# A change to a kernel

A Trainium2 kernel in Tile. Each change is traced through the code before it is run; then its result is given, and at the end why.

## The inputs

From the reference program:

~~~python
D_MODEL = 1024
BATCH = 1
SEQ = 256
DEPTH = 1
MEM_LEN = 256
DA_HEADS = 8
DA_DK = D_MODEL // (2 * DA_HEADS)
DA_DV = 2 * DA_DK
Q_BLOCK = 128
RET_HEADS = 4
RET_DV = D_MODEL // RET_HEADS
RET_DK = RET_DV // 2
RET_CHUNK = 128
MEM_HEADS = 4
MEM_DH = D_MODEL // MEM_HEADS
N_BRANCH = 3
BRANCH_W = D_MODEL
N_GROUPS = 4
EXPERTS_PER_GROUP = 4
N_EXPERTS = N_GROUPS * EXPERTS_PER_GROUP
EXPERT_TOPK = 2
D_FF_EXPERT = D_MODEL // 2
DEEPNORM_ALPHA = (2.0 * DEPTH) ** 0.25
DEEPNORM_BETA = (8.0 * DEPTH) ** -0.25
EPS = 1e-5
SPLIT_SIZES = (DA_HEADS * 2 * DA_DK, DA_HEADS * 2 * DA_DK, DA_HEADS * DA_DV,
               RET_HEADS * RET_DK, RET_HEADS * RET_DK, RET_HEADS * RET_DV, RET_HEADS * RET_DV,
               MEM_HEADS * MEM_DH, N_BRANCH * D_MODEL)
SPLIT_POINTS = tuple(int(v) for v in np.cumsum(SPLIT_SIZES)[:-1])
IN_WIDTH = int(sum(SPLIT_SIZES))
VALUE_SLOTS = (2, 5)
kernel_name = 'hybrid_diffattn_retention_memxattn_hmoe_deepnorm'
~~~

The reference program's inputs, by name, type and shape:

~~~text
x: float32 [1, 256, 1024]
mem: float32 [1, 256, 1024]
w_in: float32 [1, 1024, 10240]
b_gate: float32 [1, 3072]
w_mem_kv: float32 [1, 1024, 2048]
da_lambda: float32 [1, 4, 64]
da_norm_g: float32 [1, 128]
ret_gn_g: float32 [1, 1024]
ret_gn_b: float32 [1, 1024]
w_branch: float32 [1, 3, 1024, 1024]
w_o: float32 [1, 1024, 1024]
ln1_g: float32 [1, 1024]
ln1_b: float32 [1, 1024]
w_rg: float32 [1, 1024, 4]
b_rg: float32 [1, 4]
w_re: float32 [1, 1024, 16]
b_re: float32 [1, 16]
w1: float32 [1, 16, 1024, 512]
w3: float32 [1, 16, 1024, 512]
w2: float32 [1, 16, 512, 1024]
ln2_g: float32 [1, 1024]
ln2_b: float32 [1, 1024]
~~~

## The kernel

This version passes the check below.

~~~python
import math
from contextlib import ExitStack
import concourse.bass as bass
import concourse.tile as tile
from concourse import mybir
from concourse._compat import with_exitstack
from concourse.masks import make_identity
F32 = mybir.dt.float32
F32R = mybir.dt.float32r
I32 = mybir.dt.int32
AF = mybir.ActivationFunctionType
OP = mybir.AluOpType
AX = mybir.AxisListType
PSUM = bass.MemoryType.PSUM
T, D = 256, 1024
KC = D // 128
NT = T // 128
ALPHA = 2.0 ** 0.25
EPS = 1e-5
LAM0 = 0.2
DA_H, RET_H, MEM_H = 8, 4, 4
NE = 16
FF = 512
SLOTS = 64
BIG = 1e30
RAW_BUFS = 5
HL_BUFS = 5
FALLBACK = True
class Weights:
    def __init__(self, nc, pools, blocks):
        self.nc = nc
        self.raw_p, self.hl_p = pools
        self.halves = [h for b in blocks for h in b]
        self.n = 2 * len(self.halves)
        self.raw, self.hl = {}, {}
        self.loaded = 0
        self.ready = 0
    def load(self, upto):
        while self.loaded < min(upto, len(self.halves)):
            t = self.raw_p.tile([128, 4, 512], F32, name="raw")
            src = self.halves[self.loaded]
            dst = t if src.shape[1] == 4 else t.rearrange("p (a b) n -> p a (b n)", a=2)
            self.nc.sync.dma_start(dst, src)
            self.raw[self.loaded] = t
            self.loaded += 1
    def split(self, upto):
        nc = self.nc
        while self.ready < min(upto, self.n):
            j = self.ready
            r = self.raw[j // 2][:, 2 * (j % 2):2 * (j % 2) + 2, :]
            hi = self.hl_p.tile([128, 2, 512], F32R, name="hi")
            lo = self.hl_p.tile([128, 2, 512], F32R, name="lo")
            nc.scalar.copy(hi, r)
            nc.vector.tensor_sub(lo, r, hi)
            self.hl[j] = (hi, lo)
            self.ready += 1
            if j % 2 == 1:
                del self.raw[j // 2]
                self.load(j // 2 + 1 + RAW_BUFS)
def half_views(w):
    v = w.rearrange("(k p) n -> p k n", p=128)
    n = v.shape[1]
    return [v[:, i:i + 4, :] for i in range(0, n, 4)]
@with_exitstack
def tile_block(
    ctx: ExitStack,
    tc: tile.TileContext,
    xT: bass.AP,
    memT: bass.AP,
    x: bass.AP,
    w_in: bass.AP,
    w_mem_kv: bass.AP,
    cols: bass.AP,
    da_lambda: bass.AP,
    w_branch: bass.AP,
    w_o: bass.AP,
    ln: bass.AP,
    w_r: bass.AP,
    b_r: bass.AP,
    w1: bass.AP,
    w3: bass.AP,
    w2: bass.AP,
    out: bass.AP,
):
    nc = tc.nc
    ctx.enter_context(tc.manual_schedule())
    consts = ctx.enter_context(tc.tile_pool(name="consts", bufs=1))
    reg = ctx.enter_context(tc.tile_pool(name="reg", bufs=1))
    raw_p = ctx.enter_context(tc.tile_pool(name="rawp", bufs=RAW_BUFS))
    hl_p = ctx.enter_context(tc.tile_pool(name="hlp", bufs=HL_BUFS))
    work = ctx.enter_context(tc.tile_pool(name="work", bufs=2))
    tags = {"mp": ("wA", 3), "daz": ("wA", 3), "sig": ("wB", 3), "mpT": ("wB", 3), "daT": ("wC", 2), "dao": ("wC", 2),
            "daa": ("wD", 2)}
    def temp(shape, name, dt=F32):
        tag, bufs = tags[name]
        return work.tile(shape, dt, name=name, tag=tag, bufs=bufs)
    small = ctx.enter_context(tc.tile_pool(name="small", bufs=3))
    psum = ctx.enter_context(tc.tile_pool(name="psum", bufs=4, space=PSUM))
    def region(i, shape, dt=F32, name="r"):
        return reg.tile(shape, dt, name=f"{name}_{i}", tag=f"R{i}")
    def bank(tag, shape, bufs=4):
        t = psum.tile([128, 512], F32, name=tag, tag=tag, bufs=bufs)
        if shape is None:
            return t
        a, b = shape
        return t.rearrange("p (a b) -> p a b", a=a)
    win = w_in[0]
    wkv = w_mem_kv[0]
    wbr = w_branch[0]
    def block(w, c0):
        return half_views(w[:, c0:c0 + 512])
    names, blocks = [], []
    def add(kind, g, src, c0):
        names.append((kind, g))
        blocks.append(block(src, c0))
    for i in range(2):
        add("mk", i, wkv, 512 * i)
        add("mq", i, win, 6144 + 512 * i)
        add("mv", i, wkv, 1024 + 512 * i)
    for i in range(2):
        add("dq", i, win, 512 * i)
        add("dk", i, win, 1024 + 512 * i)
        add("dv", i, win, 2048 + 512 * i)
    add("rq", 0, win, 3072)
    add("rk", 0, win, 3584)
    for i in range(2):
        add("rv", i, win, 4096 + 512 * i)
    for n in (2, 0, 1):
        if n == 1:
            for i in range(2):
                add("rg", i, win, 5120 + 512 * i)
        for i in range(2):
            add(f"g{n}", i, win, 7168 + 1024 * n + 512 * i)
        for i in range(2):
            add(f"b{n}", i, wbr[n], 512 * i)
    wo_l = block(w_o[0], 0)
    wo_r = block(w_o[0], 512)
    blocks.append([wo_l[0], wo_r[0]])
    blocks.append([wo_l[1], wo_r[1]])
    n1 = 4 * len(blocks)
    def expert_blocks(e):
        a = half_views(w1[0, e])
        b = half_views(w3[0, e])
        v = w2[0, e].rearrange("(k p) n -> p k n", p=128)
        return a, b, [v[:, 0:2, :], v[:, 2:4, :]]
    ex = [expert_blocks(e) for e in range(NE)]
    blocks.append(ex[0][0])
    for e in range(NE):
        blocks.append(ex[e][1])
        if e + 1 < NE:
            blocks.append(ex[e + 1][0])
        blocks.append(ex[e][2])
    W = Weights(nc, (raw_p, hl_p), blocks)
    cols_t = consts.tile([128, 24 + 8 + 8 + 1], F32, name="cols_t")
    mraw = raw_p.tile([128, KC, T], F32, name="raw")
    nc.sync.dma_start(mraw, memT.rearrange("(k p) t -> p k t", p=128))
    W.load(1)
    xraw = raw_p.tile([128, KC, T], F32, name="raw")
    nc.sync.dma_start(xraw, xT.rearrange("(k p) t -> p k t", p=128))
    W.load(RAW_BUFS - 2)
    nc.scalar.dma_start(cols_t, cols)
    lam_t = temp([128, 4, 64], "daz")
    nc.scalar.dma_start(lam_t, bass.AP(tensor=da_lambda.tensor, offset=da_lambda.offset, ap=[[0, 128], [1, 256]]))
    br_t = consts.tile([128, 20], F32, name="br_t")
    nc.scalar.dma_start(br_t, bass.AP(tensor=b_r.tensor, offset=b_r.offset, ap=[[0, 128], [1, 20]]))
    def split_to(hi, lo, src, step):
        n = src.shape[1]
        for k in range(0, n, step):
            nc.scalar.copy(hi[:, k:k + step], src[:, k:k + step])
            nc.vector.tensor_sub(lo[:, k:k + step], src[:, k:k + step], hi[:, k:k + step])
    mh = region(2, [128, KC, T], F32R, "mh")
    ml = region(3, [128, KC, T], F32R, "ml")
    split_to(mh, ml, mraw, 2)
    xh = region(0, [128, KC, T], F32R, "xh")
    xl = region(1, [128, KC, T], F32R, "xl")
    ident = consts.tile([128, 128], F32, name="ident")
    make_identity(nc, ident)
    fold = consts.tile([128, 64], F32, name="fold")
    nc.gpsimd.tensor_add(fold, ident[:, 0:64], ident[:, 64:128])
    dist = consts.tile([128, 384], F32, name="dist")
    nc.gpsimd.iota(dist[:, 0:256], pattern=[[-1, 256]], base=128, channel_multiplier=1, allow_small_or_imprecise_dtypes=True)
    nc.gpsimd.affine_select(out=dist[:, 0:256], in_=dist[:, 0:256], pattern=[[-1, 256]], compare_op=OP.is_ge,
                            fill=BIG, base=128, channel_multiplier=1)
    nc.gpsimd.tensor_copy(dist[:, 256:384], dist[:, 128:256])
    rel = temp([128, 256], "daa")
    nc.gpsimd.iota(rel, pattern=[[1, 256]], base=0, channel_multiplier=-1, allow_small_or_imprecise_dtypes=True)
    nc.gpsimd.affine_select(out=rel, in_=rel, pattern=[[1, 256]], compare_op=OP.is_ge, fill=1e5, base=0,
                            channel_multiplier=-1)
    decay = consts.tile([128, RET_H, 256], F32, name="decay")
    for h in range(RET_H):
        nc.scalar.activation(decay[:, h, :], rel, AF.Exp, scale=math.log(1.0 - 2.0 ** (-5.0 - h)))
    before = consts.tile([128, 128], F32, name="before")
    nc.gpsimd.memset(before, 1.0)
    nc.gpsimd.affine_select(out=before, in_=before, pattern=[[1, 128]], compare_op=OP.is_gt, fill=0.0, base=0,
                            channel_multiplier=-1)
    ones = consts.tile([128, 128], F32, name="ones")
    nc.gpsimd.memset(ones, 1.0)
    mhalf = consts.tile([128, 2], F32, name="mhalf")
    nc.gpsimd.memset(mhalf, -0.5)
    slot1 = consts.tile([128, SLOTS], F32, name="slot1")
    nc.gpsimd.iota(slot1, pattern=[[1, SLOTS]], base=1, channel_multiplier=0, allow_small_or_imprecise_dtypes=True)
    lprod = temp([128, 2, 64], "daT")
    nc.vector.tensor_mul(lprod, lam_t[:, 0:4:2, :], lam_t[:, 1:4:2, :])
    lsum = small.tile([128, 2], F32, name="lsum", bufs=1)
    nc.vector.reduce_sum(lsum, lprod, axis=AX.X)
    lexp = small.tile([128, 2], F32, name="lexp", bufs=1)
    nc.scalar.activation(lexp, lsum, AF.Exp)
    neglam = consts.tile([128, 1], F32, name="neglam")
    nc.vector.tensor_sub(neglam, lexp[:, 1:2], lexp[:, 0:1])
    nc.vector.tensor_scalar(neglam, neglam, -LAM0, None, op0=OP.add)
    W.split(2)
    split_to(xh, xl, xraw, 2)
    del mraw, xraw
    W.load(RAW_BUFS)
    W.split(HL_BUFS)
    mm = {}
    def stationary(j, first, hi, lo, ah, al, k0):
        if first:
            mm[j // 4] = [bank("mm", (2, 256)) for _ in range(2)]
        for kk in range(2):
            k = k0 + kk
            for c in range(4):
                p = mm[j // 4][c // 2][:, c % 2, :]
                cs = slice(c * 128, c * 128 + 128)
                for i, (w, a) in enumerate(((hi, ah), (hi, al), (lo, ah))):
                    nc.tensor.matmul(p, w[:, kk, cs], a[:, k, :], start=(k == 0 and i == 0 and c % 2 == 0),
                                     stop=(k == KC - 1 and i == 2), skip_group_check=True)
    def moving(j, first, hi, lo, ah, al, k0):
        if first:
            mm[j // 4] = [bank("mm", None) for _ in range(2)]
        for kk in range(2):
            k = k0 + kk
            for t in range(NT):
                p = mm[j // 4][t]
                ts = slice(t * 128, t * 128 + 128)
                for i, (w, a) in enumerate(((hi, ah), (lo, ah), (hi, al))):
                    nc.tensor.matmul(p, a[:, k, ts], w[:, kk, :], start=(k == 0 and i == 0),
                                     stop=(k == KC - 1 and i == 2))
    R = {}
    R["mk"] = region(4, [128, KC, T], name="mk")
    R["mq"] = region(6, [128, KC, T], name="mq")
    R["mv"] = region(5, [128, NT, D], name="mv")
    def copy_out(dst, src, scale, eng):
        if eng == 0:
            nc.scalar.activation(dst, src, AF.Copy, scale=scale)
        elif scale == 1.0:
            nc.vector.tensor_copy(dst, src)
        else:
            nc.vector.tensor_scalar(dst, src, scale, None, op0=OP.mult)
    def evac_T(key, g, banks, scale):
        for i, p in enumerate(banks):
            c = 4 * g + 2 * i
            copy_out(R[key][:, c:c + 2, :], p, scale, i)
    def evac_rows(key, g, banks):
        for t, p in enumerate(banks):
            copy_out(R[key][:, t, 512 * g:512 * g + 512], p, 1.0, t)
    def evac(kind, g, banks):
        if kind in ("mk", "rq", "dk"):
            evac_T(kind, g, banks, 1.0)
        elif kind == "mq":
            evac_T(kind, g, banks, 256.0 ** -0.5)
        elif kind == "dq":
            evac_T(kind, g, banks, 64.0 ** -0.5)
        elif kind == "rk":
            evac_T(kind, g, banks, 128.0 ** -0.5)
        elif kind in ("mv", "dv", "rv"):
            evac_rows(kind, g, banks)
        elif kind == "rg":
            for i, p in enumerate(banks):
                c = 4 * g + 2 * i
                s = temp([128, 2, 256], "sig")
                nc.scalar.activation(s, p, AF.Sigmoid)
                nc.vector.tensor_mul(s, s, p)
                nc.vector.tensor_mul(R["yr"][:, c:c + 2, :], s, R["yr"][:, c:c + 2, :])
        elif kind[0] == "g":
            n = int(kind[1])
            if g == 0:
                R["gate"] = region(2, [128, KC, T], name="gate")
            for i in range(4):
                c = 4 * g + i
                nc.scalar.activation(R["gate"][:, c, :], banks[i // 2][:, i % 2, :], AF.Sigmoid,
                                     bias=cols_t[:, 8 * n + c:8 * n + c + 1])
        elif kind[0] == "b":
            n = int(kind[1])
            for i, p in enumerate(banks):
                c = slice(4 * g + 2 * i, 4 * g + 2 * i + 2)
                if n == 2:
                    nc.vector.tensor_mul(R["merged"][:, c, :], R["gate"][:, c, :], p)
                else:
                    s = temp([128, 2, 256], "sig")
                    nc.vector.tensor_mul(s, R["gate"][:, c, :], p)
                    nc.vector.tensor_add(R["merged"][:, c, :], R["merged"][:, c, :], s)
                if n == 1:
                    nc.scalar.copy(R["oh"][:, c, :], R["merged"][:, c, :])
                    nc.vector.tensor_sub(R["ol"][:, c, :], R["merged"][:, c, :], R["oh"][:, c, :])
    side = {}
    def at(slot, f, *a):
        side.setdefault(slot, []).append((f, a))
    def rsqrt_eps(dst, src, scale=1.0):
        nc.vector.tensor_scalar(dst, src, scale, EPS, op0=OP.mult, op1=OP.add)
        nc.gpsimd.tensor_tensor(dst, dst, mhalf[:, 0:dst.shape[1]], op=OP.pow)
    M = {}
    def mem_scores(h, t):
        if t == 0:
            M[h, "s"] = bank("sd", (2, 256))
        for i in range(2):
            nc.tensor.matmul(M[h, "s"][:, t, :], R["mq"][:, 2 * h + i, t * 128:t * 128 + 128],
                             R["mk"][:, 2 * h + i, :], start=(i == 0), stop=(i == 1))
    def mem_softmax(h):
        s = M.pop((h, "s"))
        st = small.tile([128, 4, 2], F32, name="mst")
        nc.vector.reduce_max(st[:, 0, :], s, axis=AX.X)
        nc.vector.tensor_scalar(st[:, 1, :], st[:, 0, :], -1.0, None, op0=OP.mult)
        p = temp([128, 2, 256], "mp")
        for t in range(NT):
            nc.scalar.activation(p[:, t, :], s[:, t, :], AF.Exp, bias=st[:, 1, t:t + 1], accum_out=st[:, 2, t:t + 1])
        nc.vector.reciprocal(st[:, 3, :], st[:, 2, :])
        for t in range(NT):
            nc.vector.tensor_scalar(p[:, t, :], p[:, t, :], st[:, 3, t:t + 1], None, op0=OP.mult)
        M[h, "p"] = p
    def mem_transpose(h):
        p = M.pop((h, "p"))
        b = bank("sd", (2, 256))
        for m in range(2):
            for t in range(NT):
                nc.tensor.transpose(b[:, m, t * 128:t * 128 + 128], p[:, t, m * 128:m * 128 + 128], ident)
        pT = temp([128, 2, 256], "mpT")
        nc.scalar.copy(pT, b)
        M[h, "pT"] = pT
    def mem_av(h, e):
        if e == 0:
            M[h, "y"] = bank("sd", (2, 256))
        for m in range(2):
            c = 256 * h + 128 * e
            nc.tensor.matmul(M[h, "y"][:, e, :], R["mv"][:, m, c:c + 128], M[h, "pT"][:, m, :],
                             start=(m == 0), stop=(m == 1))
        if e == 1:
            y = M.pop((h, "y"))
            if h == 0:
                R["ym"] = region(7, [128, KC, T], name="ym")
            nc.vector.tensor_copy(R["ym"][:, 2 * h:2 * h + 2, :], y)
    A = {}
    slopes = [2.0 ** (-8.0 * (h + 1.0) / DA_H) for h in range(DA_H)]
    def da_scores(h):
        s = [bank("sd", None) for _ in range(2)]
        for c in range(2):
            ps = slice(64 * c, 64 * c + 64)
            nc.tensor.matmul(s[c][:, 0:256], R["dq"][ps, h, 128:256], R["dk"][ps, h, :], start=True, stop=True)
        for c in range(2):
            ps = slice(64 * c, 64 * c + 64)
            nc.tensor.matmul(s[c][:, 256:384], R["dq"][ps, h, 0:128], R["dk"][ps, h, 0:128], start=True, stop=True)
        z = temp([128, 2, 384], "daz")
        for c in range(2):
            nc.vector.scalar_tensor_tensor(z[:, c, :], dist, -slopes[h], s[c][:, 0:384], op0=OP.mult, op1=OP.add)
        A[h, "z"] = z
    def da_softmax(h):
        z = A[h, "z"]
        st = small.tile([128, 4, 4], F32, name="dst")
        nc.vector.reduce_max(st[:, 0, 0:2], z[:, :, 0:256], axis=AX.X)
        nc.vector.reduce_max(st[:, 0, 2:4], z[:, :, 256:384], axis=AX.X)
        nc.vector.tensor_scalar(st[:, 1, :], st[:, 0, :], -1.0, None, op0=OP.mult)
        for i in range(4):
            ks = slice(0, 256) if i < 2 else slice(256, 384)
            nc.scalar.activation(z[:, i % 2, ks], z[:, i % 2, ks], AF.Exp, bias=st[:, 1, i:i + 1],
                                 accum_out=st[:, 2, i:i + 1])
        A[h, "st"] = st
    def da_combine(h):
        z, st = A.pop((h, "z")), A.pop((h, "st"))
        nc.vector.reciprocal(st[:, 3, :], st[:, 2, :])
        nc.vector.tensor_scalar(st[:, 0, 0:4:2], st[:, 3, 1:4:2], neglam, None, op0=OP.mult)
        a = temp([128, 384], "daa")
        for t, ks in ((0, slice(0, 256)), (1, slice(256, 384))):
            nc.vector.tensor_scalar(a[:, ks], z[:, 1, ks], st[:, 0, 2 * t:2 * t + 1], None, op0=OP.mult)
            nc.vector.scalar_tensor_tensor(a[:, ks], z[:, 0, ks], st[:, 3, 2 * t:2 * t + 1], a[:, ks],
                                           op0=OP.mult, op1=OP.add)
        A[h, "a"] = a
    def da_transpose(h):
        a = A.pop((h, "a"))
        b = bank("sd", None)
        for i in range(3):
            nc.tensor.transpose(b[:, i * 128:i * 128 + 128], a[:, i * 128:i * 128 + 128], ident)
        aT = temp([128, 384], "daT")
        nc.scalar.copy(aT, b[:, 0:384])
        A[h, "aT"] = aT
    def da_av(h):
        aT = A.pop((h, "aT"))
        vs = slice(128 * h, 128 * h + 128)
        b = bank("sd", None)
        nc.tensor.matmul(b[:, 0:128], aT[:, 256:384], R["dv"][:, 0, vs], start=True, stop=True)
        for m in range(2):
            nc.tensor.matmul(b[:, 128:256], aT[:, 128 * m:128 * m + 128], R["dv"][:, m, vs], start=(m == 0),
                             stop=(m == 1))
        st = small.tile([128, 2], F32, name="dss")
        o = temp([128, 2, 128], "dao")
        for t in range(NT):
            nc.scalar.activation(o[:, t, :], b[:, 128 * t:128 * t + 128], AF.Square, accum_out=st[:, t:t + 1])
        rs = small.tile([128, 2], F32, name="drs")
        rsqrt_eps(rs, st, 1.0 / 128)
        for t in range(NT):
            nc.vector.tensor_scalar(o[:, t, :], b[:, 128 * t:128 * t + 128], rs[:, t:t + 1], None, op0=OP.mult)
        A[h, "o"] = o
    def da_out(h):
        o = A.pop((h, "o"))
        b = bank("sd", None)
        for t in range(NT):
            nc.tensor.transpose(b[:, 128 * t:128 * t + 128], o[:, t, :], ident)
        if h == 0:
            R["yd"] = region(6, [128, KC, T], name="yd")
        nc.vector.tensor_scalar(R["yd"][:, h, :], b[:, 0:256], cols_t[:, 40:41], 1.0 - LAM0, op0=OP.mult, op1=OP.mult)
    G = {}
    def ret_scores(h):
        b = bank("sd", None)
        nc.tensor.matmul(b[:, 0:256], R["rk"][:, h, 0:128], R["rq"][:, h, :], start=True, stop=True)
        nc.tensor.matmul(b[:, 256:384], R["rk"][:, h, 128:256], R["rq"][:, h, 128:256], start=True, stop=True)
        s = temp([128, 384], "daa")
        nc.vector.tensor_mul(s[:, 0:256], b[:, 0:256], decay[:, h, :])
        nc.vector.tensor_mul(s[:, 256:384], b[:, 256:384], decay[:, h, 0:128])
        G[h, "s"] = s
    def ret_av(h):
        s = G.pop((h, "s"))
        vs = slice(256 * h, 256 * h + 256)
        b = bank("sd", (2, 256))
        nc.tensor.matmul(b[:, 0, :], s[:, 0:128], R["rv"][:, 0, vs], start=True, stop=True)
        nc.tensor.matmul(b[:, 1, :], s[:, 128:256], R["rv"][:, 0, vs], start=True, stop=False)
        nc.tensor.matmul(b[:, 1, :], s[:, 256:384], R["rv"][:, 1, vs], start=False, stop=True)
        o = temp([128, 2, 256], "mp")
        for t in range(NT):
            bs = small.tile([128, 6], F32, name="bns")
            mv = small.tile([128, 2], F32, name="bnm")
            rs = small.tile([128, 1], F32, name="bnr")
            nc.vector.bn_stats(bs, b[:, t, :])
            nc.vector.bn_aggr(mv, bs)
            rsqrt_eps(rs, mv[:, 1:2])
            nc.vector.tensor_scalar(o[:, t, :], b[:, t, :], mv[:, 0:1], rs, op0=OP.subtract, op1=OP.mult)
        G[h, "o"] = o
    def ret_out(h):
        o = G.pop((h, "o"))
        b = bank("sd", (2, 256))
        for e in range(2):
            for t in range(NT):
                nc.tensor.transpose(b[:, e, t * 128:t * 128 + 128], o[:, t, e * 128:e * 128 + 128], ident)
        if h == 0:
            R["yr"] = region(10, [128, KC, T], name="yr")
        for e in range(2):
            c = 2 * h + e
            nc.scalar.activation(R["yr"][:, c, :], b[:, e, :], AF.Identity, scale=cols_t[:, 24 + c:25 + c],
                                 bias=cols_t[:, 32 + c:33 + c])
    slot = {}
    for gi, (kind, g) in enumerate(names):
        slot[kind, g] = 4 * gi
    def done(kind, g):
        return slot[kind, g] + 4
    for h in range(MEM_H):
        s = done("mv", 0) + 4 * h if h < 2 else done("mv", 1) + 4 * (h - 2)
        at(s, mem_scores, h, 0)
        at(s + 1, mem_scores, h, 1)
        at(s + 1, mem_softmax, h)
        at(s + 4, mem_transpose, h)
        at(s + 6, mem_av, h, 0)
        at(s + 7, mem_av, h, 1)
    for h in range(DA_H):
        s = done("dv", 0) + 3 * h if h < 4 else done("dv", 1) + 3 * (h - 4)
        at(s, da_scores, h)
        at(s + 1, da_softmax, h)
        at(s + 2, da_combine, h)
        at(s + 4, da_transpose, h)
        at(s + 6, da_av, h)
        at(s + 9, da_out, h)
    for h in range(RET_H):
        s = done("rv", 1) + 2 + 3 * h
        at(s, ret_scores, h)
        at(s + 2, ret_av, h)
        at(s + 5, ret_out, h)
    def split_y(key):
        R["fh"] = region(8, [128, KC, T], F32R, name="fh")
        R["fl"] = region(9, [128, KC, T], F32R, name="fl")
        src = R[key]
        for k in range(0, KC, 2):
            nc.scalar.copy(R["fh"][:, k:k + 2, :], src[:, k:k + 2, :])
            nc.vector.tensor_sub(R["fl"][:, k:k + 2, :], src[:, k:k + 2, :], R["fh"][:, k:k + 2, :])
    def start_group(kind, g):
        if g:
            return
        if kind == "dq":
            R["dq"] = region(2, [128, KC, T], name="dq")
            R["dk"] = region(3, [128, KC, T], name="dk")
            R["dv"] = region(8, [128, NT, D], name="dv")
        elif kind == "rq":
            t = region(4, [128, KC, T], name="rqk")
            R["rq"], R["rk"] = t[:, 0:4, :], t[:, 4:8, :]
        elif kind == "rv":
            R["rv"] = region(5, [128, NT, D], name="rv")
        elif kind == "b2":
            R["merged"] = region(3, [128, KC, T], name="merged")
        elif kind == "b1":
            R["oh"] = region(0, [128, KC, T], F32R, "oh")
            R["ol"] = region(1, [128, KC, T], F32R, "ol")
    def pre_group(kind, g):
        if g:
            return
        if kind == "b2":
            split_y("ym")
        elif kind == "b0":
            split_y("yd")
        elif kind == "b1":
            split_y("yr")
    nproj = 4 * len(names)
    for j in range(nproj):
        kind, g = names[j // 4]
        first = j % 4 == 0
        if first:
            start_group(kind, g)
        hi, lo = W.hl[j]
        if kind[0] == "m" and kind != "mq":
            ah, al = mh, ml
        elif kind[0] == "b":
            ah, al = R["fh"], R["fl"]
        else:
            ah, al = xh, xl
        f = moving if kind in ("mv", "dv", "rv") else stationary
        f(j, first, hi, lo, ah, al, 2 * (j % 4))
        del W.hl[j]
        if j % 4 == 3:
            evac(kind, g, mm.pop(j // 4))
        W.split(j + 1 + HL_BUFS)
        for fn, a in side.pop(j, []):
            fn(*a)
        if j % 4 == 2 and j + 2 < nproj:
            pre_group(*names[j // 4 + 1])
    assert not side
    xt = []
    for t in range(NT):
        xt.append(reg.tile([128, D], F32, name=f"xt{t}", tag=f"R7{t}"))
        nc.scalar.dma_start(xt[t], x[0, t * 128:t * 128 + 128, :])
    ln1 = region(4, [128, 2, D], name="ln1")
    nc.scalar.dma_start(ln1, bass.AP(tensor=ln.tensor, offset=ln.offset, ap=[[0, 128], [1, 2 * D]]))
    wr_t = temp([128, KC, 20], "mpT")
    nc.scalar.dma_start(wr_t, w_r.rearrange("(k p) n -> p k n", p=128))
    z = [[bank("mm", None) for _ in range(2)] for _ in range(NT)]
    x1 = region(6, [128, NT, D], name="x1")
    x1h = region(8, [128, NT, D], F32R, "x1h")
    x1l = region(9, [128, NT, D], F32R, "x1l")
    x1T = region(2, [128, KC, T], name="x1T")
    L = small.tile([128, NT, 20], F32, name="L", bufs=1)
    def wo_mm(i, t):
        hi, lo = W.hl[nproj + i]
        hf = (i // 2) % 2
        for kk in range(2):
            k = 4 * (i // 4) + 2 * (i % 2) + kk
            ts = slice(t * 128, t * 128 + 128)
            for n, (w, a) in enumerate(((hi, R["oh"]), (lo, R["oh"]), (hi, R["ol"]))):
                nc.tensor.matmul(z[t][hf], a[:, k, ts], w[:, kk, :], start=(k == 0 and n == 0),
                                 stop=(k == KC - 1 and n == 2))
    def layer_norm(dst, src, gb):
        st = small.tile([128, 2, 6], F32, name="lnst")
        mv = small.tile([128, 2], F32, name="lnmv")
        rs = small.tile([128, 1], F32, name="lnrs")
        for h in range(2):
            nc.vector.bn_stats(st[:, h, :], src[:, 512 * h:512 * h + 512])
        nc.vector.bn_aggr(mv, st)
        rsqrt_eps(rs, mv[:, 1:2])
        for h in range(2):
            hs = slice(512 * h, 512 * h + 512)
            nc.vector.tensor_scalar(src[:, hs], src[:, hs], mv[:, 0:1], rs, op0=OP.subtract, op1=OP.mult)
            nc.vector.tensor_mul(src[:, hs], src[:, hs], gb[:, 0, hs])
            nc.vector.tensor_add(dst[:, hs], src[:, hs], gb[:, 1, hs])
    def ln1_tile(t):
        for h in range(2):
            hs = slice(512 * h, 512 * h + 512)
            nc.vector.scalar_tensor_tensor(xt[t][:, hs], xt[t][:, hs], ALPHA, z[t][h], op0=OP.mult, op1=OP.add)
        layer_norm(x1[:, t, :], xt[t], ln1)
        for h in range(2):
            hs = slice(512 * h, 512 * h + 512)
            nc.scalar.copy(x1h[:, t, hs], x1[:, t, hs])
    def logits_tile(t):
        for h in range(2):
            b = bank("sd", (4, 128))
            for i in range(4):
                k = 4 * h + i
                nc.tensor.transpose(b[:, i, :], x1[:, t, k * 128:k * 128 + 128], ident)
            nc.scalar.copy(x1T[:, 4 * h:4 * h + 4, t * 128:t * 128 + 128], b)
        b = bank("sd", None)
        for k in range(KC):
            nc.tensor.matmul(b[:, 0:20], x1T[:, k, t * 128:t * 128 + 128], wr_t[:, k, :], start=(k == 0),
                             stop=(k == KC - 1))
        nc.vector.tensor_add(L[:, t, :], b[:, 0:20], br_t)
        nc.vector.tensor_sub(x1l[:, t, :], x1[:, t, :], x1h[:, t, :])
    for i in range(4):
        for t in range(NT):
            wo_mm(i, t)
        del W.hl[nproj + i]
        W.split(nproj + i + 1 + HL_BUFS)
    for i in range(4, 8):
        wo_mm(i, 0)
    ln1_tile(0)
    for i in range(4, 8):
        wo_mm(i, 1)
    ln1_tile(1)
    logits_tile(0)
    logits_tile(1)
    for i in range(4, 8):
        del W.hl[nproj + i]
    W.split(nproj + 8 + HL_BUFS)
    n_done = [nproj + 8]
    def st_tile(shape, name):
        return small.tile(shape, F32, name=name, bufs=1)
    rank4 = st_tile([128, 4], "rank4")
    nc.gpsimd.iota(rank4, pattern=[[-1, 4]], base=4, channel_multiplier=0, allow_small_or_imprecise_dtypes=True)
    rank_b = rank4[:, None, :].to_broadcast([128, NT, 4])
    def first_max(v, mx, oh):
        nc.vector.reduce_max(mx, v, axis=AX.X)
        nc.vector.tensor_tensor(oh, v, mx[:, :, None].to_broadcast([128, NT, 4]), op=OP.is_equal)
        nc.vector.tensor_mul(oh, oh, rank_b)
        f = small.tile([128, NT], F32, name="fm")
        nc.vector.reduce_max(f, oh, axis=AX.X)
        nc.vector.tensor_tensor(oh, oh, f[:, :, None].to_broadcast([128, NT, 4]), op=OP.is_equal)
    gmax, goh = st_tile([128, NT], "gmax"), st_tile([128, NT, 4], "goh")
    first_max(L[:, :, 0:4], gmax, goh)
    gex, gsum = st_tile([128, NT, 4], "gex"), st_tile([128, NT], "gsum")
    nc.vector.tensor_sub(gex, L[:, :, 0:4], gmax[:, :, None].to_broadcast([128, NT, 4]))
    nc.scalar.activation(gex, gex, AF.Exp)
    esel = st_tile([128, NT, 4, 4], "esel")
    for t in range(NT):
        nc.vector.tensor_mul(esel[:, t], L[:, t, 4:20].rearrange("p (g e) -> p g e", g=4),
                             goh[:, t, :, None].to_broadcast([128, 4, 4]))
    sel = st_tile([128, NT, 4], "sel")
    nc.vector.reduce_sum(sel, esel.rearrange("p t g e -> p t e g"), axis=AX.X)
    m1, o1 = st_tile([128, NT], "m1"), st_tile([128, NT, 4], "o1")
    first_max(sel, m1, o1)
    sel2 = st_tile([128, NT, 4], "sel2")
    nc.vector.scalar_tensor_tensor(sel2, o1, -BIG, sel, op0=OP.mult, op1=OP.add)
    m2, o2 = st_tile([128, NT], "m2"), st_tile([128, NT, 4], "o2")
    first_max(sel2, m2, o2)
    o12 = st_tile([128, NT, 4], "o12")
    nc.vector.tensor_add(o12, o1, o2)
    Am = st_tile([128, NT, 4, 4], "Am")
    for t in range(NT):
        nc.vector.tensor_mul(Am[:, t], goh[:, t, :, None].to_broadcast([128, 4, 4]),
                             o12[:, t, None, :].to_broadcast([128, 4, 4]))
    Af = Am.rearrange("p t g e -> p t (g e)")
    pb = bank("sd", None)
    nc.tensor.matmul(pb[:, 0:16], before, Af[:, 0, :], start=True, stop=True)
    nc.tensor.matmul(pb[:, 16:32], ones, Af[:, 0, :], start=True, stop=False)
    nc.tensor.matmul(pb[:, 16:32], before, Af[:, 1, :], start=False, stop=True)
    nc.tensor.matmul(pb[:, 32:48], ones, Af[:, 0, :], start=True, stop=False)
    nc.tensor.matmul(pb[:, 32:48], ones, Af[:, 1, :], start=False, stop=True)
    place = consts.tile([128, NT, NE], F32, name="place")
    nc.vector.scalar_tensor_tensor(place, pb[:, 0:32].rearrange("p (t e) -> p t e", t=NT), 1.0, Af, op0=OP.add,
                                   op1=OP.mult)
    counts = consts.tile([128, NE + 1], I32, name="counts")
    cnt_f = st_tile([128, NE + 1], "cnt_f")
    nc.vector.tensor_copy(cnt_f[:, 0:NE], pb[:, 32:48])
    Cw = consts.tile([128, NT, NE], F32, name="Cw")
    def route_weights():
        nc.vector.reduce_max(cnt_f[:, NE:], cnt_f[:, 0:NE], axis=AX.X)
        nc.vector.tensor_copy(counts, cnt_f)
        nc.vector.reduce_sum(gsum, gex, axis=AX.X)
        d12 = st_tile([128, NT], "d12")
        nc.vector.tensor_sub(d12, m2, m1)
        nc.scalar.activation(d12, d12, AF.Exp)
        den = st_tile([128, NT], "den")
        nc.vector.scalar_tensor_tensor(den, d12, 1.0, gsum, op0=OP.add, op1=OP.mult)
        c1 = st_tile([128, NT], "c1")
        nc.vector.reciprocal(c1, den)
        c2 = st_tile([128, NT], "c2")
        nc.vector.tensor_mul(c2, c1, d12)
        for t in range(NT):
            nc.vector.tensor_scalar(o12[:, t], o1[:, t], c1[:, t:t + 1], None, op0=OP.mult)
            nc.vector.scalar_tensor_tensor(o12[:, t], o2[:, t], c2[:, t:t + 1], o12[:, t], op0=OP.mult, op1=OP.add)
            nc.vector.tensor_mul(Cw[:, t].rearrange("p (g e) -> p g e", g=4),
                                 goh[:, t, :, None].to_broadcast([128, 4, 4]),
                                 o12[:, t, None, :].to_broadcast([128, 4, 4]))
    B = {}
    sel_t = region(3, [128, 2, NT, 4, 2, SLOTS], F32R, "sel")
    def batch_select(key, entries):
        s = sel_t[:, key % 2]
        if entries[0][0] != entries[1][0]:
            e0 = entries[0][0]
            for t in range(NT):
                nc.vector.tensor_tensor(s[:, t, :, 0, :], slot1[:, None, :].to_broadcast([128, 4, SLOTS]),
                                        place[:, t, e0:e0 + 4, None].to_broadcast([128, 4, SLOTS]), op=OP.is_equal)
        else:
            for i, (e, base) in enumerate(entries):
                q = small.tile([128, NT], F32, name="plc")
                nc.vector.tensor_scalar(q, place[:, :, e], -float(base), None, op0=OP.add)
                nc.vector.tensor_tensor(s[:, :, i, 0, :], slot1[:, None, :].to_broadcast([128, NT, SLOTS]),
                                        q[:, :, None].to_broadcast([128, NT, SLOTS]), op=OP.is_equal)
        B[key, "S"] = s
    def batch_gather(key, i):
        if i == 0:
            a, b = (0, 1) if key % 2 == 0 and key < 4 else (4, 5)
            B[key, "xg"] = [region(r, [128, 4, 4, 2, SLOTS], F32R, "xg") for r in (a, b)]
        k0, part = 2 * (i // 2), i % 2
        src = x1l if part else x1h
        s = B[key, "S"]
        b = bank("sd", (2, 256))
        for kk in range(2):
            k = k0 + kk
            for t in range(NT):
                nc.tensor.matmul(b[:, kk, :], src[:, t, k * 128:k * 128 + 128], s[:, t, :, 0, :], start=(t == 0),
                                 stop=(t == 1))
        dst = B[key, "xg"][k0 // 4][:, k0 % 4:k0 % 4 + 2, :, part, :]
        v = b.rearrange("p k (e s) -> p k e s", e=4)
        if i % 2:
            nc.vector.tensor_copy(dst, v)
        else:
            nc.scalar.copy(dst, v)
    def batch_back(key, i, e):
        if i == 0:
            B[key, "ST"] = reg.tile([128, 4, T], F32R, name="ST", tag=f"R7{key % 2}")
            for t in range(NT):
                nc.gpsimd.tensor_copy(B[key, "S"][:, t, :, 1, :], B[key, "S"][:, t, :, 0, :])
        s = B[key, "S"].bitcast(F32).rearrange("p t e a s -> p t e (a s)")
        b = bank("sd", None)
        for t in range(NT):
            nc.tensor.transpose(b[:, t * 128:t * 128 + 128], s[:, t, i, :], ident)
        for t in range(NT):
            nc.tensor.matmul(b[:, 256:257], s[:, t, i, :], Cw[:, t, e:e + 1], start=(t == 0), stop=(t == 1))
        nc.scalar.copy(B[key, "ST"][:, i, :], b[:, 0:256])
        c = small.tile([128, 1], F32, name="cslot", bufs=8)
        nc.vector.tensor_copy(c, b[:, 256:257])
        B[key, "c", i] = c
    acc = []
    started = [False]
    E = {}
    def up(wq, j0, key, i, name, extra=None):
        p = bank("sd", None)
        for q in range(4):
            hi, lo = wq.hl[j0 + q]
            for kk in range(2):
                k = 2 * q + kk
                a = B[key, "xg"][k // 4][:, k % 4, i].rearrange("p a s -> p (a s)")
                for n, w in enumerate((hi, lo)):
                    nc.tensor.matmul(p, a, w[:, kk, :], start=(k == 0 and n == 0), stop=(k == KC - 1 and n == 1))
            del wq.hl[j0 + q]
            wq.split(j0 + q + 1 + HL_BUFS)
            if extra:
                extra(q)
        r = temp([128, 512], name)
        if name == "mp":
            nc.scalar.copy(r, p)
        else:
            nc.vector.tensor_copy(r, p)
        return r
    def fold_T(p, r, n):
        for f in range(4):
            nc.tensor.matmul(p[:, n, f * SLOTS:f * SLOTS + SLOTS], r[:, f * 128:f * 128 + 128], fold, start=True,
                             stop=True)
    def act_h(p):
        sh = temp([128, 256], "dao")
        nc.scalar.activation(sh, p[:, 0, :], AF.Silu)
        hm = temp([128, 4, SLOTS], "daa")
        nc.vector.tensor_mul(hm, sh.rearrange("p (f s) -> p f s", f=4), p[:, 1, :].rearrange("p (f s) -> p f s", f=4))
        hh = temp([128, 4, 2, SLOTS], "sig", F32R)
        nc.scalar.copy(hh[:, :, 0, :], hm)
        nc.vector.tensor_sub(hh[:, :, 1, :], hm, hh[:, :, 0, :])
        return hh
    def down(wq, j0, hh, c, extra=None):
        p = [bank("sd", None) for _ in range(2)]
        for q in range(4):
            hi, lo = wq.hl[j0 + q]
            for h in range(2):
                for n, w in enumerate((hi, lo)):
                    nc.tensor.matmul(p[h], hh[:, q].rearrange("p a s -> p (a s)"), w[:, h, :],
                                     start=(q == 0 and n == 0), stop=(q == 3 and n == 1))
            del wq.hl[j0 + q]
            wq.split(j0 + q + 1 + HL_BUFS)
            if extra:
                extra(q)
        y = reg.tile([128, 2, D], F32R, name="y", tag=("R2", "R10")[E.setdefault("ny", 0) % 2])
        E["ny"] += 1
        for h in range(2):
            hs = slice(512 * h, 512 * h + 512)
            nc.scalar.activation(y[:, 0, hs], p[h], AF.Copy, scale=c)
            nc.vector.scalar_tensor_tensor(y[:, 1, hs], p[h], c, y[:, 0, hs], op0=OP.mult, op1=OP.subtract)
        return y
    def scatter(y, st):
        if not acc:
            acc.extend([[bank("mm", None) for _ in range(2)] for _ in range(NT)])
        first = not started[0]
        started[0] = True
        for t in range(NT):
            for h in range(2):
                for n in range(2):
                    nc.tensor.matmul(acc[t][h], st[:, t * 128:t * 128 + 128], y[:, n, 512 * h:512 * h + 512],
                                     start=(first and n == 0), stop=True, skip_group_check=True)
    def prep(b):
        es = [(4 * b + i, 0) for i in range(4)]
        q = [lambda: batch_select(b, es)]
        for i in range(8):
            q.append(lambda i=i: batch_gather(b, i))
        for i in range(4):
            q.append(lambda i=i: batch_back(b, i, 4 * b + i))
        return q
    todo = prep(0)
    for f in todo[:9]:
        f()
    route_weights()
    todo = todo[9:]
    def piece(_):
        if todo:
            todo.pop(0)()
    j = n_done[0]
    h1 = up(W, j, 0, 0, "mp", piece)
    j += 4
    y_prev = None
    for e in range(NE):
        if e % 4 == 2 and e < 12:
            todo.extend(prep(e // 4 + 1))
        h3 = up(W, j, e // 4, e % 4, "mpT", piece)
        j += 4
        pT = bank("sd", (2, 256))
        fold_T(pT, h1, 0)
        if y_prev is not None:
            scatter(*y_prev)
        fold_T(pT, h3, 1)
        hh = act_h(pT)
        if e + 1 < NE:
            h1 = up(W, j, (e + 1) // 4, (e + 1) % 4, "mp", piece)
            j += 4
        if e == 12:
            ln2 = region(0, [128, 2, D], name="ln2")
            nc.scalar.dma_start(ln2, bass.AP(tensor=ln.tensor, offset=ln.offset + 2 * D, ap=[[0, 128], [1, 2 * D]]))
        y = down(W, j, hh, B[e // 4, "c", e % 4], piece)
        j += 4
        y_prev = (y, B[e // 4, "ST"][:, e % 4, :])
    scatter(*y_prev)
    assert j == W.n and not todo
    if FALLBACK:
        most = nc.values_load(counts[0:1, NE:NE + 1], min_val=0, max_val=T)
        with tc.If(most > SLOTS, preferred_fallthrough_block=False):
            for e in range(NE):
                cnt = nc.values_load(counts[0:1, e:e + 1], min_val=0, max_val=T)
                with tc.If(cnt > SLOTS, preferred_fallthrough_block=False):
                    key = 4 + e
                    batch_select(key, [(e, SLOTS * i) for i in range(4)])
                    for i in range(8):
                        batch_gather(key, i)
                    for i in range(4):
                        batch_back(key, i, e)
                    for i in range(1, 4):
                        a, b3, c2 = ex[e]
                        wq = Weights(nc, (raw_p, hl_p), [a, b3, c2])
                        wq.load(RAW_BUFS)
                        wq.split(HL_BUFS)
                        r1 = up(wq, 0, key, i, "mp")
                        r3 = up(wq, 4, key, i, "mpT")
                        pT = bank("sd", (2, 256))
                        fold_T(pT, r1, 0)
                        fold_T(pT, r3, 1)
                        y = down(wq, 8, act_h(pT), B[key, "c", i])
                        scatter(y, B[key, "ST"][:, i, :])
    for t in range(NT):
        f = reg.tile([128, D], F32, name=f"f{t}", tag=f"R7{t}")
        for h in range(2):
            hs = slice(512 * h, 512 * h + 512)
            nc.vector.scalar_tensor_tensor(f[:, hs], x1[:, t, hs], ALPHA, acc[t][h], op0=OP.mult, op1=OP.add)
        layer_norm(f, f, ln2)
        nc.sync.dma_start(out[0, t * 128:t * 128 + 128, :], f)
def kernel(**inputs):
    import numpy as np
    import concourse.bacc as bacc
    from concourse.bass_utils import run_bass_kernel_spmd
    v = {k: np.asarray(a) for k, a in inputs.items()}
    x, mem = v["x"][0], v["mem"][0]
    cols = np.concatenate([v["b_gate"][0].reshape(24, 128), v["ret_gn_g"][0].reshape(8, 128),
                           v["ret_gn_b"][0].reshape(8, 128), v["da_norm_g"][0].reshape(1, 128)], axis=0).T
    ln = np.concatenate([v["ln1_g"], v["ln1_b"], v["ln2_g"], v["ln2_b"]], axis=0)
    w_r = np.concatenate([v["w_rg"][0], v["w_re"][0]], axis=1)
    b_r = np.concatenate([v["b_rg"], v["b_re"]], axis=1)
    feeds = dict(xT=x.T, memT=mem.T, x=v["x"], w_in=v["w_in"], w_mem_kv=v["w_mem_kv"], cols=cols,
                 da_lambda=v["da_lambda"], w_branch=v["w_branch"], w_o=v["w_o"], ln=ln, w_r=w_r, b_r=b_r,
                 w1=v["w1"], w3=v["w3"], w2=v["w2"])
    nc = bacc.Bacc("TRN2", target_bir_lowering=False, num_devices=1)
    arrays, args = {}, []
    for name, a in feeds.items():
        a = np.ascontiguousarray(a)
        arrays[f"in_{name}_dram"] = a
        args.append(nc.dram_tensor(f"in_{name}_dram", a.shape, mybir.dt.from_np(a.dtype), kind="ExternalInput").ap())
    args.append(nc.dram_tensor("out_0_dram", (1, T, D), F32, kind="ExternalOutput").ap())
    with tile.TileContext(nc) as tc:
        tile_block(tc, *args)
    r = run_bass_kernel_spmd(nc, [arrays], core_ids=[0])
    return r.results[0]["out_0_dram"]
~~~

## The check

Each version is built for the chip and then run in the instruction-level simulator with its race detector on. The run must end, and the outputs must be finite and agree with the reference within bounds. A version can fail by a data race, a semaphore race, a deadlock, NaN or inf, wrong values, a read of memory that it has not written, or a refusal by the build. The simulator fills memory that was never written with NaN and refuses most reads of bytes that still belong to an earlier tile. Tile gives a tile its slot at its first write; tiles of one tag take their slots in the order in which the code first writes them, while other ready work may be reordered; a deadlock over slots is found when the kernel is built.

## Change 1, to the kernel above

~~~diff
--- before.py
+++ after.py
@@ -7,6 +7,7 @@
 from concourse.masks import make_identity
 F32 = mybir.dt.float32
 F32R = mybir.dt.float32r
+BF16 = mybir.dt.bfloat16
 I32 = mybir.dt.int32
 AF = mybir.ActivationFunctionType
 OP = mybir.AluOpType
@@ -25,6 +26,7 @@
 BIG = 1e30
 RAW_BUFS = 5
 HL_BUFS = 5
+AHEAD = 5
 FALLBACK = True
 class Weights:
     def __init__(self, nc, pools, blocks):
@@ -189,11 +191,11 @@
     decay = consts.tile([128, RET_H, 256], F32, name="decay")
     for h in range(RET_H):
         nc.scalar.activation(decay[:, h, :], rel, AF.Exp, scale=math.log(1.0 - 2.0 ** (-5.0 - h)))
-    before = consts.tile([128, 128], F32, name="before")
+    before = consts.tile([128, 128], BF16, name="before")
     nc.gpsimd.memset(before, 1.0)
     nc.gpsimd.affine_select(out=before, in_=before, pattern=[[1, 128]], compare_op=OP.is_gt, fill=0.0, base=0,
                             channel_multiplier=-1)
-    ones = consts.tile([128, 128], F32, name="ones")
+    ones = consts.tile([128, 128], BF16, name="ones")
     nc.gpsimd.memset(ones, 1.0)
     mhalf = consts.tile([128, 2], F32, name="mhalf")
     nc.gpsimd.memset(mhalf, -0.5)
@@ -561,30 +563,31 @@
         rsqrt_eps(rs, mv[:, 1:2])
         for h in range(2):
             hs = slice(512 * h, 512 * h + 512)
-            nc.vector.tensor_scalar(src[:, hs], src[:, hs], mv[:, 0:1], rs, op0=OP.subtract, op1=OP.mult)
-            nc.vector.tensor_mul(src[:, hs], src[:, hs], gb[:, 0, hs])
-            nc.vector.tensor_add(dst[:, hs], src[:, hs], gb[:, 1, hs])
+            nc.vector.scalar_tensor_tensor(src[:, hs], src[:, hs], mv[:, 0:1], gb[:, 0, hs], op0=OP.subtract,
+                                           op1=OP.mult)
+            nc.vector.scalar_tensor_tensor(dst[:, hs], src[:, hs], rs, gb[:, 1, hs], op0=OP.mult, op1=OP.add)
     def ln1_tile(t):
         for h in range(2):
             hs = slice(512 * h, 512 * h + 512)
             nc.vector.scalar_tensor_tensor(xt[t][:, hs], xt[t][:, hs], ALPHA, z[t][h], op0=OP.mult, op1=OP.add)
         layer_norm(x1[:, t, :], xt[t], ln1)
+    def logits_tile(t):
+        lb = bank("sd", None)
         for h in range(2):
             hs = slice(512 * h, 512 * h + 512)
-            nc.scalar.copy(x1h[:, t, hs], x1[:, t, hs])
-    def logits_tile(t):
-        for h in range(2):
             b = bank("sd", (4, 128))
             for i in range(4):
                 k = 4 * h + i
                 nc.tensor.transpose(b[:, i, :], x1[:, t, k * 128:k * 128 + 128], ident)
             nc.scalar.copy(x1T[:, 4 * h:4 * h + 4, t * 128:t * 128 + 128], b)
-        b = bank("sd", None)
-        for k in range(KC):
-            nc.tensor.matmul(b[:, 0:20], x1T[:, k, t * 128:t * 128 + 128], wr_t[:, k, :], start=(k == 0),
-                             stop=(k == KC - 1))
-        nc.vector.tensor_add(L[:, t, :], b[:, 0:20], br_t)
-        nc.vector.tensor_sub(x1l[:, t, :], x1[:, t, :], x1h[:, t, :])
+            for k in range(4 * h, 4 * h + 4):
+                nc.tensor.matmul(lb[:, 0:20], x1T[:, k, t * 128:t * 128 + 128], wr_t[:, k, :], start=(k == 0),
+                                 stop=(k == KC - 1))
+        for h in range(2):
+            hs = slice(512 * h, 512 * h + 512)
+            nc.scalar.copy(x1h[:, t, hs], x1[:, t, hs])
+            nc.vector.tensor_sub(x1l[:, t, hs], x1[:, t, hs], x1h[:, t, hs])
+        return lb
     for i in range(4):
         for t in range(NT):
             wo_mm(i, t)
@@ -595,12 +598,14 @@
     ln1_tile(0)
     for i in range(4, 8):
         wo_mm(i, 1)
-    ln1_tile(1)
-    logits_tile(0)
-    logits_tile(1)
     for i in range(4, 8):
         del W.hl[nproj + i]
-    W.split(nproj + 8 + HL_BUFS)
+    lb = [None, None]
+    lb[0] = logits_tile(0)
+    ln1_tile(1)
+    lb[1] = logits_tile(1)
+    for t in range(NT):
+        nc.vector.tensor_add(L[:, t, :], lb[t][:, 0:20], br_t)
     n_done = [nproj + 8]
     def st_tile(shape, name):
         return small.tile(shape, F32, name=name, bufs=1)
@@ -633,7 +638,7 @@
     first_max(sel2, m2, o2)
     o12 = st_tile([128, NT, 4], "o12")
     nc.vector.tensor_add(o12, o1, o2)
-    Am = st_tile([128, NT, 4, 4], "Am")
+    Am = small.tile([128, NT, 4, 4], BF16, name="Am", bufs=1)
     for t in range(NT):
         nc.vector.tensor_mul(Am[:, t], goh[:, t, :, None].to_broadcast([128, 4, 4]),
                              o12[:, t, None, :].to_broadcast([128, 4, 4]))
@@ -733,14 +738,15 @@
                 for n, w in enumerate((hi, lo)):
                     nc.tensor.matmul(p, a, w[:, kk, :], start=(k == 0 and n == 0), stop=(k == KC - 1 and n == 1))
             del wq.hl[j0 + q]
-            wq.split(j0 + q + 1 + HL_BUFS)
-            if extra:
-                extra(q)
+            if q < 3:
+                if extra:
+                    extra(q)
+                wq.split(j0 + q + 1 + AHEAD)
         r = temp([128, 512], name)
-        if name == "mp":
-            nc.scalar.copy(r, p)
-        else:
-            nc.vector.tensor_copy(r, p)
+        nc.scalar.copy(r, p)
+        wq.split(j0 + 4 + AHEAD)
+        if extra:
+            extra(3)
         return r
     def fold_T(p, r, n):
         for f in range(4):
@@ -764,15 +770,19 @@
                     nc.tensor.matmul(p[h], hh[:, q].rearrange("p a s -> p (a s)"), w[:, h, :],
                                      start=(q == 0 and n == 0), stop=(q == 3 and n == 1))
             del wq.hl[j0 + q]
-            wq.split(j0 + q + 1 + HL_BUFS)
-            if extra:
-                extra(q)
+            if q < 3:
+                wq.split(j0 + q + 1 + AHEAD)
+                if extra:
+                    extra(q)
         y = reg.tile([128, 2, D], F32R, name="y", tag=("R2", "R10")[E.setdefault("ny", 0) % 2])
         E["ny"] += 1
         for h in range(2):
             hs = slice(512 * h, 512 * h + 512)
             nc.scalar.activation(y[:, 0, hs], p[h], AF.Copy, scale=c)
             nc.vector.scalar_tensor_tensor(y[:, 1, hs], p[h], c, y[:, 0, hs], op0=OP.mult, op1=OP.subtract)
+        wq.split(j0 + 4 + AHEAD)
+        if extra:
+            extra(3)
         return y
     def scatter(y, st):
         if not acc:
@@ -793,12 +803,18 @@
             q.append(lambda i=i: batch_back(b, i, 4 * b + i))
         return q
     todo = prep(0)
-    for f in todo[:9]:
+    for f in todo[:5]:
         f()
-    route_weights()
+    W.split(n_done[0] + HL_BUFS)
+    first = todo[5:9]
     todo = todo[9:]
     def piece(_):
-        if todo:
+        if first:
+            first.pop(0)()
+            first.pop(0)()
+            if not first:
+                route_weights()
+        elif todo:
             todo.pop(0)()
     j = n_done[0]
     h1 = up(W, j, 0, 0, "mp", piece)
~~~

### Trace

1. The diff, in order.
- Constants: `BF16`, `AHEAD = 5`.
- `before`, `ones`: [128,128], F32 to BF16, in `consts`.
- `layer_norm`: three vector passes per half become two.
- `ln1_tile`: the `x1h` copies move to `logits_tile`.
- `logits_tile`: an "sd" bank `lb` is accumulated between transposes, and `x1h`/`x1l` are written per half at the end.
- Wo tail: `logits_tile(0)` moves before `ln1_tile(1)`, `L` is written after both, and a `W.split` is removed.
- `Am`: BF16.
- `up`: splits and extras reordered, `scalar.copy` for both names.
- `down`: the last split and extra move after `y`.
- Start of experts: `todo[:5]` runs, then the split; `first` holds gathers 4 to 7; `route_weights()` moves into `piece`.

2. BF16 operands. `before` and `ones` are read by the five `pb` matmuls, and their partner `Af` is now BF16 too, so each matmul has two operands of one dtype. All values are 0 or 1, exact in bf16, and products are accumulated in FP32 in PSUM. Token counts reach at most 256, exact in FP32. `Af` also enters `place` as a tensor input beside the `pb` PSUM input; that is one PSUM input, and the output is F32. The writers `memset`, `affine_select` and `tensor_mul` write SBUF, so PSUM's narrow-write rule does not apply. The Trainium skill does not say which dtypes `affine_select` takes; nothing printed restricts it.

3. `pb` groups. Does a later `start=True` in the same bank spoil an open sum? The Trainium skill's PSUM page says such a start clears the bits of the whole bank, not the data. Columns 16:32 start and finish before columns 32:48 start, and the columns are disjoint. No sum is lost.

4. `layer_norm`. The first pass gives (src − mean)·g, the second (that)·rs + b, algebraically the old result. `mv[:, 0:1]` and `rs` are [128,1] FP32 scalars. All operands start at partition 0, so the quadrant warnings do not arise. For LN2, `dst` and `src` are the same `f` with the same slice: exact overlap rather than a shifted one. `rs` comes from GpSimd's `pow`, and the dependency is seen through the `rs` tile.

5. `logits_tile(0)`. Does `lb` survive the transposes between its matmuls? h=0 transposes k=0..3 into `b`, copies to `x1T`, then matmuls k=0..3 into `lb` with start at k=0. h=1 does k=4..7, with stop at k=7. The transposes write a different live bank, so their clearing does not reach `lb`. Each `x1T` block is copied before its matmul reads it.

6. Slots of "sd" in this stretch. `lb[0]` stays live through `logits_tile(1)`, whose tiles are `b`, `lb[1]`, `b`. The peak is two `lb` plus one `b`, three banks in four slots. If slots went strictly round, the sixth first write would land on `lb[0]`, whose reader is the later `tensor_add`, behind the vector subtractions that wait on ACT: a cycle. Is allocation a strict ring? In the earlier `up`, `p` stays live across four `batch_back` banks, the fifth being requested before `p` is copied, and that bank's ACT copy precedes `p`'s. A ring would have closed a cycle there, yet that version builds. Slots are therefore taken as they become free, and each `b` is freed by its `x1T` copy. No cycle.

7. `x1h`, `x1l`, `L`. Both halves of `x1h` are written before the `x1l` subtraction of that half, and both before any gather. `L[:, 0]` and `L[:, 1]` are written before `first_max(L[:, :, 0:4], ...)`. All bytes have a writer.

8. Weight splits. During Wo the last split reaches `nproj+9`, so `hl` holds `nproj+4..nproj+8`, five pairs. The removed split to `nproj+13` returns as `W.split(n_done[0] + HL_BUFS)`, with the same target, after `del` of four entries. First `up`, j0=nproj+8: q=0 uses an entry already split before that call, q=1..3 use entries 9..11 past `nproj`. After q=0 the split reaches j0+6, and after the copy j0+9. `AHEAD` equals `HL_BUFS`, so five pairs remain live. In the final `down`, `min(upto, self.n)` ends the loop. In the fallback, `extra` is None and the splits still run.

9. First gathers. Does `up` read `xg` before it is written? `todo[:5]` is select plus gathers 0..3, k0 = 0,0,2,2, both parts, so k=0..3. `up` q=0 reads k=0,1; then `piece` runs gathers 4 and 5, k=4,5. q=1 reads k=2,3; then gathers 6 and 7, k=6,7, then `route_weights()`. q=2 reads k=4,5 and q=3 reads k=6,7. Each read follows its write with one trip to spare.

10. Banks there: `p` is live while gathers 4..7 pass through the other three. Gather copies alternate ACT and vector and wait only on earlier PE work, so banks free without needing `p`. Accumulation in `p` resumes in its own bank.

11. The name `first`. The projection loop assigns it a bool, but the list assignment comes before any `piece` call; `scatter` has a local one, and nothing rebinds the outer name later. The closure sees the list.

12. Where `Cw` and the slots are due. `route_weights` writes `Cw` after q=1; `batch_back(0,0)` runs after q=2 and `batch_back(0,1)` after the copy. Backs 2 and 3 fall in the e=0 `h3` pass. `down` for e=0 needs `c,0`; e=2 needs `c,2`. All are present. `counts` is written long before `values_load`.

13. Middle and last trips. At e=2, thirteen pieces enter; `h3` takes four, `h1` four (through gather 6), `down` four (gather 7, backs 0..2), and e=3's `h3` takes back 3. The e=4 `h1`, key 1, comes later. The last prep enters at e=10 and drains at e=11, so `assert not todo` holds.

14. Moves past the copies. In `up`, `p` is now freed by the ACT copy before the fourth piece, and in `down` both `p` banks are read into `y` first. Demand for "sd" falls. `y` alternates R2 and R10 as before, while pieces write R0/R1, R4/R5, R70/R71 or `sel_t`, none of them `y`.

15. Weighing. The riskiest accesses are `up` at q=2 reading k=4,5, closed by the paired `first.pop(0)()` after q=0, and the long-lived `lb[0]`, closed by the peak of three banks with free-slot allocation. A residual doubt is the bf16 `affine_select`. The forecast is that the version runs and agrees with the reference.

Verdict before the run: it passes the check (chance of passing: 89 in 100).

### Result

The version passed the check.

## Why change 1 passed

A near version read memory that it had not written, or went out of bounds:

~~~text
RuntimeError: Attempt to read data for sbuf tensor xg_1_4481 (id: 528) accessed memory that's potentially conflicting with
  - ol_1_3953 (line 102, id: 455)
~~~

From that version to this one:

~~~diff
--- before.py
+++ after.py
@@ -812,4 +812,5 @@
         if first:
             first.pop(0)()
+            first.pop(0)()
             if not first:
                 route_weights()
~~~

The place most exposed is the first `up`, which starts when only `todo[:5]` has run: `batch_select` and gathers 0 to 3, so chunks k=0..3 of `xg`, both parts. `up` reads k = 2q, 2q+1 with both parts, through `[:, k % 4, i]`.

`piece` pops twice. Gathers 4 and 5 (k=4,5) follow q=0, and gathers 6 and 7 (k=6,7) follow q=1, so q=2 and q=3 read chunks already written.

The near version lacks the second `first.pop(0)()`. Then gather 4 follows q=0, 5 follows q=1 and 6 follows q=2. The q=2 read still holds. At q=3 the part=1 half of k=6,7 is missing: gather 7 runs only in `extra(3)`, after q=3's matmuls and the copy of `p`.

For key 0 those chunks lie in region 1, the tile `xg_1`, on tag R1, last held by `ol`. The message names that pair, `xg_1_4481` against `ol_1_3953`.

The rule, from the code, is that gathers 2q and 2q+1 must be written before trip q. The check supplies the refusal of bytes still belonging to an earlier tile. Neither version was run on a chip.

The trace in hindsight. Step 9 decided it: the gathers are paired against q=0..3, each pair from q=1 on one trip ahead, which recounts correctly; only its "one trip to spare" does not hold for q=0, whose gathers 0 and 1 run just before it. Step 15 misplaces the risk: "`up` at q=2 reading k=4,5, closed by the paired `first.pop(0)()` after q=0". With single pops gathers 4 and 5 still precede q=2; the trip that needs the second pop is q=3, for gather 7. The other counts stand: five pairs in `hl`, three "sd" banks at the peak, thirteen pieces spread over e=2 and e=3. Step 6 infers free-slot allocation from the earlier `up`; that argument recounts, and the pass agrees with it. The pass also settles, for the build and simulator, step 2's doubt about `affine_select` on a BF16 tile.

To carry over. When producers are moved from ahead of a loop into its trips, list for each trip which pieces exist before its reads, counting every part of a hi/lo pair, and check the last trip as well as the first newly exposed one.
